# A change to a kernel

A Trainium2 kernel in Tile. Each change is traced through the code before it is run; then its result is given, and at the end why.

## The inputs

From the reference program:

~~~python
D_MODEL = 1024
BATCH = 1
SEQ = 256
DEPTH = 2
HEAD_DIM = 64
N_DIFF_HEADS = 4
DIFF_QK_WIDTH = N_DIFF_HEADS * 2 * HEAD_DIM
DIFF_V_WIDTH = N_DIFF_HEADS * 2 * HEAD_DIM
N_DIL_HEADS = 8
DIL_WIDTH = N_DIL_HEADS * HEAD_DIM
MIX_WIDTH = DIFF_V_WIDTH + DIL_WIDTH
PROJ_WIDTH = 2 * DIFF_QK_WIDTH + DIFF_V_WIDTH + 3 * DIL_WIDTH
DIL_PATTERNS = ((128, 1), (512, 4), (2048, 16))
Q_BLOCK = 128
D_FF = 2816
ROPE_THETA = 10000.0
EPS = 1e-6
SUBLN_EPS = 1e-5
LAMBDA_STD = 0.1
NEG_INF = -1e30
kernel_name = 'hybrid_diffattn_dilated_macaron'
_drawn_inputs = setup_inputs
def setup_inputs(seed: int = 0) -> dict:
    key = jax.random.key(seed)
    ks = jax.random.split(key, 24)
    f32 = jnp.float32
    def nrm(k, shape, scale):
        return jax.random.normal(k, shape, f32) * scale
    def gain(k, shape):
        return 1.0 + 0.02 * jax.random.normal(k, shape, f32)
    return {
        'x': jax.random.normal(ks[0], (BATCH, SEQ, D_MODEL), f32),
        'positions': jnp.arange(SEQ, dtype=jnp.int32),
        'ffn1_norm': gain(ks[1], (DEPTH, D_MODEL)),
        'ffn1_gate': nrm(ks[2], (DEPTH, D_MODEL, D_FF), D_MODEL ** -0.5),
        'ffn1_up': nrm(ks[3], (DEPTH, D_MODEL, D_FF), D_MODEL ** -0.5),
        'ffn1_down': nrm(ks[4], (DEPTH, D_FF, D_MODEL), D_FF ** -0.5),
        'mix_norm': gain(ks[5], (DEPTH, D_MODEL)),
        'w_in': nrm(ks[6], (DEPTH, D_MODEL, PROJ_WIDTH), D_MODEL ** -0.5),
        'lambda_q1': nrm(ks[7], (DEPTH, HEAD_DIM), LAMBDA_STD),
        'lambda_k1': nrm(ks[8], (DEPTH, HEAD_DIM), LAMBDA_STD),
        'lambda_q2': nrm(ks[9], (DEPTH, HEAD_DIM), LAMBDA_STD),
        'lambda_k2': nrm(ks[10], (DEPTH, HEAD_DIM), LAMBDA_STD),
        'subln_gain': gain(ks[11], (DEPTH, 2 * HEAD_DIM)),
        'dil_gain': gain(ks[12], (DEPTH, DIL_WIDTH)),
        'w_out': nrm(ks[13], (DEPTH, MIX_WIDTH, D_MODEL), MIX_WIDTH ** -0.5),
        'ffn2_norm': gain(ks[14], (DEPTH, D_MODEL)),
        'ffn2_gate': nrm(ks[15], (DEPTH, D_MODEL, D_FF), D_MODEL ** -0.5),
        'ffn2_up': nrm(ks[16], (DEPTH, D_MODEL, D_FF), D_MODEL ** -0.5),
        'ffn2_down': nrm(ks[17], (DEPTH, D_FF, D_MODEL), D_FF ** -0.5),
        'final_norm': gain(ks[18], (D_MODEL,)),
    }
def setup_inputs(seed=0):
    import zlib
    import numpy as np
    out = dict(_drawn_inputs(seed))
    spreads = {}
    factors = {'ffn1_norm': 4.203,
     'lambda_q2': 5.68,
     'subln_gain': 19.28,
     'dil_gain': 16.077,
     'ffn2_norm': 6.978,
     'final_norm': 8.395}
    for name, (base, spread) in spreads.items():
        noise = np.random.default_rng([zlib.crc32(name.encode()), seed]).standard_normal(out[name].shape)
        drawn = base * np.exp(spread * noise) if base else spread * noise
        out[name] = __import__('jax').numpy.asarray(drawn.astype(out[name].dtype))
    for name, factor in factors.items():
        out[name] = (out[name] * factor).astype(out[name].dtype)
    return out
~~~

## The kernel

This version passes the check below. Parts that the changes do not touch are left out, as marked.

~~~python
import math
from contextlib import ExitStack
import numpy as np
import concourse.bass as bass
import concourse.tile as tile
from concourse import mybir
from concourse.masks import make_identity
from concourse._compat import with_exitstack
F32 = mybir.dt.float32
F32R = mybir.dt.float32r
BF16 = mybir.dt.bfloat16
I32 = mybir.dt.int32
# ... lines 13 to 16 left out
P = 128
D = 1024
S = 256
DEPTH = 2
DFF = 2816
HD = 64
# ... lines 23 to 25 left out
KD = D // P
KF = DFF // P
NT = S // P
THETA = 10000.0
EPS = 1e-6
SUBLN_EPS = 1e-5
NEG = -1e30
DIL_PATTERNS = ((128, 1), (512, 4), (2048, 16))
MAGIC = float(1.5 * 2**23)
GU = 256
ROOMS = (("A", 4), ("C", 4), ("E", 2), ("F", 2), ("G", 1), ("H", 1), ("B", 4), ("D", 4))
HK = KF // 2
DOWN = [(0, 2)] + [(k, 4) for k in range(2, KF, 4)]
def _two_pi_parts():
    parts, rest = [], 2.0 * math.pi
    for n in (9, 21, 33, 45):
        c = math.floor(rest * 2.0**n) / 2.0**n
        parts.append(c)
        rest -= c
    return parts
@with_exitstack
def trunk_kernel(ctx: ExitStack, tc: tile.TileContext, a: dict, out: bass.AP):
    nc = tc.nc
    V, A, T, G = nc.vector, nc.scalar, nc.tensor, nc.gpsimd
    cpool = ctx.enter_context(tc.tile_pool(name="cpool", bufs=1))
    wpool = ctx.enter_context(tc.tile_pool(name="wpool", bufs=1))
    spool = ctx.enter_context(tc.tile_pool(name="spool", bufs=2))
    big = ctx.enter_context(tc.tile_pool(name="big", bufs=1))
    pp = ctx.enter_context(tc.tile_pool(name="pp", bufs=1, space=PSUM))
    def acc(name):
        return pp.tile([P, 512], F32, tag="acc", name=name, bufs=4)
    def trb(name):
        return pp.tile([P, 512], F32, tag="tr", name=name, bufs=2)
    def scb(name):
        return pp.tile([P, 512], F32, tag="sc", name=name, bufs=2)
# ... lines 61 to 66 stand in the diff
    make_identity(nc, ident)
    xt = cpool.tile([P, NT, D], F32, tag="xt", name="xt")
    x = cpool.tile([P, KD, S], F32, tag="x", name="x")
    expo = cpool.tile([P, 4], F32, tag="expo", name="expo")
# ... lines 71 to 76 stand in the diff
    gains = cpool.tile([P, 6 * KD], F32, tag="gains", name="gains")
    stream = []
    for l in range(DEPTH):
        def ffn_w(gate, up, down, rows):
            for c in range(DFF // GU):
                for kh in range(2):
                    stream.append(("gu", (gate, up), l, c, kh))
            if rows:
                for kp in range(HK):
                    stream.append(("row", down, l, kp))
            else:
                for hf in range(2):
                    for k, n in DOWN:
                        stream.append(("half", down, l, hf, k, n))
        ffn_w("ffn1_gate", "ffn1_up", "ffn1_down", False)
        for c in (3, 4, 0, 1, 5, 2):
            for kh in range(2):
                stream.append(("col", "w_in", l, c, kh))
        for hf in range(2):
            for k in (4, 0):
                stream.append(("half", "w_out", l, hf, k, 4))
# ... lines 98 to 104 stand in the diff
        raw = wpool.tile([P, 2048], F32, tag="raw", name=f"raw{i}", bufs=3)
        n = 2048
        if s[0] == "gu":
            (gate, up), l, c, kh = s[1:]
# ... lines 109 to 114 stand in the diff
                        a[w][l, kh * 512 + k * P:kh * 512 + (k + nk) * P, c * GU:(c + 1) * GU].rearrange(
                            "(k p) c -> p k c", p=P),
                    )
        elif s[0] == "col":
            w, l, c, kh = s[1:]
            nc.sync.dma_start(
                raw.rearrange("p (k c) -> p k c", c=512),
                a[w][l, kh * 512:(kh + 1) * 512, c * 512:(c + 1) * 512].rearrange("(k p) c -> p k c", p=P),
            )
        elif s[0] == "half":
            w, l, hf, k, nk = s[1:]
            n = nk * 512
            nc.sync.dma_start(
                raw[:, :n].rearrange("p (k c) -> p k c", c=512),
                a[w][l, k * P:(k + nk) * P, hf * 512:(hf + 1) * 512].rearrange("(k p) c -> p k c", p=P),
            )
        else:
            w, l, kp = s[1:]
            nc.sync.dma_start(
                raw.rearrange("p (k c) -> p k c", c=D),
                a[w][l, kp * 256:(kp + 1) * 256, :].rearrange("(k p) c -> p k c", p=P),
            )
        raws.extend((raw[:, h * 1024:(h + 1) * 1024], f"{i}{h}") for h in range(n // 1024))
    def split_next():
        while not raws:
            load()
        raw, name = raws.pop(0)
        hi = wpool.tile([P, 1024], F32R, tag="hi", name=f"hi{name}", bufs=8)
        lo = wpool.tile([P, 1024], F32R, tag="lo", name=f"lo{name}", bufs=8)
        split.append((hi, lo))
        return (lambda: A.copy(hi, raw)), (lambda: V.tensor_sub(lo, raw, hi.bitcast(F32)))
    total = sum(s[5] // 2 if s[0] == "half" else 2 for s in stream)
    def take(n):
        while len(split) < state["taken"] + n:
            for f in split_next():
                f()
        state["taken"] += n
        return split[state["taken"] - n:state["taken"]]
    def free(n):
        state["freed"] += n
    def tick(n):
        got = []
        while len(got) < n and len(split) < min(state["freed"] + 8, total):
            got.append(split_next())
        return got
    def ticks(n):
        for one in tick(n):
            for f in one:
                f()
    def mm3(ps, xh, xl, wh, wl, start, stop):
        T.matmul(ps, xh, wh, start=start, stop=False)
        T.matmul(ps, xh, wl, start=False, stop=False)
        T.matmul(ps, xl, wh, start=False, stop=stop)
    def rstd_of(ss, n, eps, w, name):
        ms = spool.tile([P, 4], F32, tag="ms", name=f"ms_{name}", bufs=4)
        r = spool.tile([P, 4], F32, tag="rs", name=f"rs_{name}", bufs=4)
        V.tensor_scalar(ms[:, :w], ss[:, :w], 1.0 / n, eps, op0=ALU.mult, op1=ALU.add)
        G.tensor_tensor(r[:, :w], ms[:, :w], expo[:, :w], ALU.pow)
        return r
    def sumsq(src, n, name):
        ss = spool.tile([P, 4], F32, tag="ss", name=f"ss_{name}", bufs=4)
        junk = spool.tile([P, 512], BF16, tag="junk", name=f"junk_{name}", bufs=1)
        A.activation(junk[:, :n], src, AF.Square, accum_out=ss[:, 0:1])
        return ss
    class Normed:
        def __init__(self, gcol, name):
            self.gcol, self.name = gcol, name
            self.xs = [None] * KD
            self.r = self.row = self.sq = None
        def high(self, k, src):
            g = gains[:, self.gcol + k:self.gcol + k + 1]
            self.xs[k] = big.tile([P, 2, S], F32R, tag=f"xs{k}", name=f"xs{k}_{self.name}")
            A.activation(self.xs[k][:, 0], src, AF.Copy, scale=g)
        def low(self, k, src):
            g = gains[:, self.gcol + k:self.gcol + k + 1]
            xs = self.xs[k]
            V.scalar_tensor_tensor(xs[:, 1], src, g, xs[:, 0].bitcast(F32), op0=ALU.mult, op1=ALU.subtract)
        def square(self, k):
            if self.sq is None:
                self.sq = spool.tile([P, S], F32, tag="sq", name=f"sq_{self.name}", bufs=2)
                A.square(self.sq, x[:, k])
            else:
                one = spool.tile([P, S], F32, tag="sqk", name=f"sq{k}_{self.name}", bufs=2)
                A.square(one, x[:, k])
                G.tensor_add(self.sq, self.sq, one)
        def scale(self):
            if self.r is None:
                ps = trb(f"ssp_{self.name}")
                for t in range(NT):
                    T.matmul(ps[:, 2 * t:2 * t + 1], self.sq[:, t * P:(t + 1) * P], ones[:, 0:1], start=True, stop=True)
                self.r = rstd_of(ps.rearrange("p (t o) -> p t o", o=2)[:, 0:NT, 0], D, EPS, NT, self.name)
        def diag(self):
            self.dg = spool.tile([P, S], F32, tag="diag", name=f"diag_{self.name}", bufs=1)
            for t in range(NT):
                V.tensor_scalar(self.dg[:, t * P:(t + 1) * P], ident, self.r[:, t:t + 1], None, op0=ALU.mult)
        def scale_row(self):
            pr = trb(f"rowp_{self.name}")
            T.matmul(pr[:, :S], ones, self.dg, start=True, stop=True)
            self.row = spool.tile([P, S], F32, tag="row", name=f"row_{self.name}", bufs=2)
            A.copy(self.row, pr[:, :S])
    def mmw(ps, xs, wh, wl, start, stop):
        def low():
            T.matmul(ps[:, :S], wl, xs[:, 0], start=False, stop=False)
        def high():
            T.matmul(ps, wh, xs.rearrange("p j s -> p (j s)"), start=start, stop=stop)
# ... lines 220 to 226 stand in the diff
        def __init__(self, nm):
            self.nm, self.tiles, self.n = nm, [], 0
        def next(self):
            f = len(self.tiles)
            for tag, n in ROOMS:
                if f < n:
                    break
                f -= n
            if f == 0:
                self.cur = room(tag, [n, 2, S], F32R, f"h{tag}_{self.nm}")
            self.tiles.append(self.cur[:, f])
# ... lines 238 to 247 stand in the diff
        def finish(f, psg, psu):
            g = spool.tile([P, S], F32, tag="g", name=f"g{f}_{nm}", bufs=2)
            u = spool.tile([P, S], F32, tag="u", name=f"u{f}_{nm}", bufs=2)
            V.tensor_add(g, psg[:, :S], half_of(psg, f"g{f}_{nm}"))
# ... lines 252 to 262 stand in the diff
            hb = hid.next()
# ... lines 264 to 269 stand in the diff
            for i, (fi, j, ks) in enumerate(ORDERS["whole" if c else first]):
                f = 2 * c + fi
                if (fi, j) not in pss:
                    place = acc
                    if first == "first" and f == 2:
                        place = trb
# ... lines 276 to 299 stand in the diff
                meanwhile[c]()
# ... lines 301 to 307 stand in the diff
                w = take(len(ks) // 2)
                last = gi == len(groups) - 1
                for d in range(4):
                    for i, k in enumerate(ks):
                        hi, lo = w[i // 2]
# ... lines 313 to 347 stand in the diff
            for hf in range(2):
                ps = trb(f"xb{t}{hf}")
                for k in range(4):
                    T.transpose(ps[:, k * P:(k + 1) * P], x[:, hf * 4 + k, t * P:(t + 1) * P], ident)
                A.copy(xt[:, t, hf * 512:(hf + 1) * 512], ps)
    def last_down(hs, nx, gain):
        rh = spool.tile([P, NT], F32, tag="rh", name="rh", bufs=1)
        V.tensor_scalar(rh, nx.r[:, :NT], 0.5, None, op0=ALU.mult)
        accs = [acc(f"dn{n}_last") for n in range(4)] + [scb("dn4_last")]
        pieces = [[(accs[0], 0, 512), (accs[1], 512, 512)],
                  [(accs[2], 0, 512), (accs[3], 512, 256), (accs[4], 768, 256)]]
        for gi, kps in enumerate([(0,)] + [(k, k + 1) for k in range(1, HK, 2)]):
            w = take(2 * len(kps))
            end = kps[-1] == HK - 1
            for t in range(NT):
                tsl = slice(t * P, (t + 1) * P)
                ss = spool.tile([P, 4], F32, tag="ss", name=f"ss_fin{t}", bufs=4) if end else None
                for pi, (ps, c0, n) in enumerate(pieces[t]):
                    ps = ps[:, :n]
                    for i, (hi, lo) in enumerate(w):
                        k = 2 * kps[0] + i
                        mm3(ps, hs[k][:, 0, tsl], hs[k][:, 1, tsl], hi[:, c0:c0 + n], lo[:, c0:c0 + n], k == 0, k == KF - 1)
                    if end:
                        xs = xt[:, t, c0:c0 + n]
                        V.scalar_tensor_tensor(xs, ps, rh[:, t:t + 1], xs, op0=ALU.mult, op1=ALU.add)
                        junk = spool.tile([P, 512], BF16, tag="junk", name=f"junkf{t}{pi}", bufs=1)
                        A.activation(junk[:, :n], xs, AF.Square, accum_out=ss[:, pi:pi + 1])
                        V.tensor_mul(xs, xs, gain[c0 // 512][:, c0 % 512:c0 % 512 + n])
                if end:
                    V.reduce_sum(ss[:, 3:4], ss[:, 0:len(pieces[t])], axis=AX.X)
                    r = rstd_of(ss[:, 3:4], D, EPS, 1, f"fin{t}")
                    V.tensor_scalar(xt[:, t, 0:640], xt[:, t, 0:640], r[:, 0:1], None, op0=ALU.mult)
# ... lines 380 to 393 stand in the diff
        made = []
        def tmp(name):
            made.append(name)
            return rt[:, len(made) - 1]
# ... lines 398 to 434 stand in the diff
        for j in range(2):
            vq = spool.tile([P, HD], F32, tag="lamv", name=f"lamq{l}{j}", bufs=4)
            vk = spool.tile([P, HD], F32, tag="lamv", name=f"lamk{l}{j}", bufs=4)
            nc.sync.dma_start(vq, a[f"lambda_q{j + 1}"][l].partition_broadcast(P))
            nc.sync.dma_start(vk, a[f"lambda_k{j + 1}"][l].partition_broadcast(P))
            pr = spool.tile([P, HD], F32, tag="lamv", name=f"lamp{l}{j}", bufs=4)
            V.tensor_mul(pr, vq, vk)
            V.reduce_sum(d[:, j:j + 1], pr, axis=AX.X)
        e = spool.tile([P, 2], F32, tag="lame", name=f"lame{l}", bufs=2)
        A.activation(e, d, AF.Exp)
        neg = spool.tile([P, 1], F32, tag="lamn", name=f"lamn{l}", bufs=2)
        V.tensor_sub(neg, e[:, 1:2], e[:, 0:1])
        V.tensor_scalar(neg, neg, -lam_init, None, op0=ALU.add)
        return neg
    def mixer(l, nx, cs, consts, nxt):
        nm = f"m{l}"
        lam_init = 0.8 - 0.6 * math.exp(-0.3 * l)
        neglam = lam_of(l, lam_init)
        sg = spool.tile([P, 1], F32, tag="subg", name=f"subg{l}", bufs=2)
        nc.sync.dma_start(sg, a["subln_gain"][l].rearrange("(p o) -> p o", o=1))
        V.tensor_scalar(sg, sg, 1.0 - lam_init, None, op0=ALU.mult)
        dg = spool.tile([P, 512], F32, tag="dilg", name=f"dilg{l}", bufs=1)
        nc.sync.dma_start(dg, a["dil_gain"][l].partition_broadcast(P))
        csr = []
        def tables():
            nx.scale()
            for t in range(NT):
                ck = spool.tile([P, 2, 64], F32, tag=f"ck{t}", name=f"ck{t}_{nm}", bufs=1)
                cq = spool.tile([P, 2, 64], F32, tag=f"cq{t}", name=f"cq{t}_{nm}", bufs=1)
                V.tensor_scalar(ck, cs[:, t], nx.r[:, t:t + 1], None, op0=ALU.mult)
                V.tensor_scalar(cq, ck, HD ** -0.5, None, op0=ALU.mult)
                csr.append((cq, ck))
# ... lines 467 to 482 stand in the diff
            p4 = ps.rearrange("p (h j e) -> p h j e", j=2, e=32)
            ta = spool.tile([P, 8, 64], F32, tag="ra", name=f"ra{fam}{what}{t}_{nm}", bufs=2)
            tb = spool.tile([P, 8, 2, 32], F32, tag="rb", name=f"rb{fam}{what}{t}_{nm}", bufs=1)
            V.tensor_mul(ta, ps.rearrange("p (h e) -> p h e", e=64), c.unsqueeze(1).to_broadcast([P, 8, 64]))
            for j in range(2):
                V.tensor_mul(tb[:, :, j], p4[:, :, 1 - j],
                             s[:, j * 32:(j + 1) * 32].unsqueeze(1).to_broadcast([P, 8, 32]))
            V.tensor_add(ta, ta, tb.rearrange("p h j e -> p h (j e)"))
            def turn_qk():
                tp = trb(f"trq{fam}{what}{t}_{nm}")
# ... lines 493 to 495 left out
                dst = qT if what == "q" else kT
                if not qk[fam]:
                    qk[fam].append(room("A" if fam == "dil" else "D", [4, 4, P], F32, f"qk{fam}_{nm}"))
                o = qk[fam][0][:, 2 * (what == "k") + t]
                A.copy(o, tp.rearrange("p (k c) -> p k c", c=P))
                dst[fam, t] = o
            return turn_qk
        def value(fam, t, ps):
            r = nx.r[:, t:t + 1]
            if fam == "dil":
                v = room("GH"[t], [NH_DIL, HD + 1], F32, f"vdil{t}_{nm}")
                V.memset(v[:, :, HD:HD + 1], 1.0)
                A.activation(v[:, :, 0:HD], ps.rearrange("p (h e) -> p h e", e=HD), AF.Copy, scale=r)
            else:
                if t == 0:
                    v = late_room[0][:, 3].rearrange("p (h e) -> p h e", e=2 * HD)
                else:
                    v = room("F", [NH_DIFF, 2 * HD], F32, f"vdif{t}_{nm}")
                A.activation(v, ps.rearrange("p (h e) -> p h e", e=2 * HD), AF.Copy, scale=r)
            vs[fam, t] = v
        def scores(fam, t):
# ... lines 517 to 520 left out
            er = room("EB"[t], [4 // per * 2, per, nk], F32, f"ex{fam}{t}_{nm}")
            den = spool.tile([P, 8], F32, tag="den", name=f"den{fam}{t}_{nm}", bufs=4)
            for j in range(2):
                for g in range(4 // per):
                    ps = scb(f"sc{fam}{t}{j}{g}_{nm}")
# ... lines 526 to 532 left out
                    sm = spool.tile([P, per, nk], F32, tag="sm", name=f"sm{fam}{t}{j}{g}_{nm}", bufs=2)
                    V.tensor_add(sm, s3, mask[:, (2 - t - 1) * P:].unsqueeze(1).to_broadcast([P, per, nk]))
                    mx = spool.tile([P, 4], F32, tag="mx", name=f"mx{fam}{t}{j}{g}_{nm}", bufs=4)
                    V.tensor_reduce(mx[:, :per], sm, axis=AX.X, op=ALU.max, negate=True)
                    eb = er[:, j * (4 // per) + g]
                    for i in range(per):
                        h = 2 * (g * per + i) + j
                        ex[h] = eb[:, i]
                        A.activation(ex[h], sm[:, i], AF.Exp, bias=mx[:, i:i + 1],
                                     accum_out=den[:, h:h + 1] if fam == "dif" else None)
                    if fam == "dil":
                        V.tensor_mul(eb, eb, consts["mult"][:, (2 - t - 1) * P:].unsqueeze(1).to_broadcast([P, per, nk]))
# ... lines 545 to 556 left out
        def turn_p(fam, t):
# ... lines 558 to 566 left out
            for b in range(0, len(blocks), 4):
                tp = trb(f"trp{fam}{t}{b}_{nm}")
# ... lines 569 to 571 left out
                (A.copy if (b // 4) % 2 == 0 else V.tensor_copy)(o, tp.rearrange("p (k c) -> p k c", c=P))
                for i, (h, kt) in enumerate(blocks[b:b + 4]):
                    PT[fam, t, h, kt] = o[:, i]
        def attend_dif(t):
            ps = scb(f"avf{t}_{nm}")
            p3 = ps.rearrange("p (h e) -> p h e", e=2 * HD)
            for h in range(NH_DIFF):
                for kt in range(t + 1):
                    T.matmul(p3[:, h], PT["dif", t, 2 * h, kt], vs["dif", kt][:, h], start=kt == 0, stop=kt == t)
            rd = dens[t]
            ss = spool.tile([P, 4], F32, tag="ss", name=f"ssf{t}_{nm}", bufs=4)
            junk = spool.tile([P, 512], BF16, tag="junk", name=f"jf{t}_{nm}", bufs=1)
            for h in range(NH_DIFF):
                A.activation(junk[:, :P], p3[:, h], AF.Square, scale=rd[:, 0, h:h + 1], accum_out=ss[:, h:h + 1])
            r = rstd_of(ss, 2 * HD, SUBLN_EPS, 4, f"f{t}_{nm}")
            V.tensor_mul(r, r, rd[:, 0])
            o = spool.tile([P, NH_DIFF, 2 * HD], F32, tag="mo", name=f"mof{t}_{nm}", bufs=2)
            V.tensor_mul(o, p3, r.unsqueeze(2).to_broadcast([P, NH_DIFF, 2 * HD]))
            merge("dif", t, o.rearrange("p h e -> p (h e)"), sg)
        def attend_dil(t):
            o = spool.tile([P, NH_DIL, HD], F32, tag="mo", name=f"mol{t}_{nm}", bufs=2)
            rd = spool.tile([P, NH_DIL], F32, tag="rdl", name=f"rdl{t}_{nm}", bufs=2)
            for g in range(2):
                ps = scb(f"avl{t}{g}_{nm}")
                p3 = ps.rearrange("p (h e) -> p h e", e=P)
                for i in range(4):
                    h = 4 * g + i
                    for kt in range(t + 1):
                        T.matmul(p3[:, i, :HD + 1], PT["dil", t, h, kt], vs["dil", kt][:, h], start=kt == 0, stop=kt == t)
# ... lines 601 to 604 left out
            r = rstd_of(sumsq(of, 512, f"l{t}_{nm}"), 512, EPS, 1, f"l{t}_{nm}")
            V.scalar_tensor_tensor(of, of, r[:, 0:1], dg, op0=ALU.mult, op1=ALU.mult)
            merge("dil", t, of, None)
        def merge(fam, t, o, gain):
            tp = trb(f"trm{fam}{t}_{nm}")
# ... lines 610 to 613 left out
            if t == 0:
                mrg[fam] = room("D" if fam == "dil" else "B", [4, 2, S], F32R, f"mg{fam}_{nm}")
            mh, ml = mrg[fam][:, :, 0, tsl], mrg[fam][:, :, 1, tsl]
            if gain is None:
                A.copy(mh, t3)
                V.tensor_sub(ml, t3, mh.bitcast(F32))
            else:
                A.activation(mh, t3, AF.Copy, scale=gain[:, 0:1])
                V.scalar_tensor_tensor(ml, t3, gain[:, 0:1], mh.bitcast(F32), op0=ALU.mult, op1=ALU.subtract)
# ... lines 623 to 630 stand in the diff
                    later = []
                    for j in jobs:
                        j()
                    jobs = []
                    if what == "v":
                        value(fam, t, ps)
                    else:
                        jobs.append(rope(fam, what, t, ps))
                if what != "v":
                    if what == "k":
                        jobs.append(lambda fam=fam, t=t: (scores(fam, t), later.append(lambda: turn_p(fam, t))))
                if fam == "dil" and what == "v" and t == 1:
                    jobs.append(lambda: attend_dil(0))
                if fam == "dif" and what == "v":
                    if t == 0:
                        jobs.append(lambda: attend_dil(1))
                if t == 1:
                    free(4)
                ticks(2)
        with hot():
            for j in later + jobs:
# ... lines 652 to 694 stand in the diff
                    junk = spool.tile([P, 512], BF16, tag="junk", name=f"junk_in{t}{hf}", bufs=1)
                    A.activation(junk, xt[:, t, hf * 512:(hf + 1) * 512], AF.Square,
# ... lines 697 to 730 stand in the diff
def _constants():
    inv = np.float32(1.0) / (np.float32(THETA) ** (np.arange(0, HD, 2, dtype=np.float32) / np.float32(HD)))
    d = np.arange(P)[:, None] + P - np.arange(2 * P)[None, :]
    mult = np.zeros((P, 2 * P), np.float32)
    for window, dilation in DIL_PATTERNS:
        mult += (d >= 0) & (d <= window) & (d % dilation == 0)
    return {
        "inv": inv.astype(np.float32),
        "mask_dil": np.where(mult > 0, 0.0, NEG).astype(np.float32),
        "mask_dif": np.where(d >= 0, 0.0, NEG).astype(np.float32),
        "mult": mult,
    }
def kernel(**inputs):
# ... lines 744 to 748 left out
    for name, arr in {**given, **_constants()}.items():
# ... lines 750 to 757 left out
~~~

## The check

Each version is built for the chip and then run in the instruction-level simulator with its race detector on. The run must end, and the outputs must be finite and agree with the reference within bounds. A version can fail by a data race, a semaphore race, a deadlock, NaN or inf, wrong values, a read of memory that it has not written, or a refusal by the build. The simulator fills memory that was never written with NaN and refuses most reads of bytes that still belong to an earlier tile. Tile gives a tile its slot at its first write; tiles of one tag take their slots in the order in which the code first writes them, while other ready work may be reordered; a deadlock over slots is found when the kernel is built. The race detector takes semaphore waits and drains, with what follows from them, as order. Queue order serves between TensorE's matmuls and transposes, except in the row-tile case below; on another engine it does not order a compute instruction's write after an earlier compute instruction's read, whatever the distance. It also counts as data races, when nothing orders them, two engines on one PSUM bank and 32-partition quadrant, reads included; two matmuls from different row tiles of one tiling mode into one bank and quadrant; and two Pool instructions in which different Q7 cores both read or both write the same 16 partitions, the cores being counted from each operand's start partition. A wait on an engine's compute instruction covers its earlier compute instructions. Most reads of SBUF or PSUM bytes last written under another tensor's name are refused, padding included.

## Change 1, to the kernel above

~~~diff
--- before.py
+++ after.py
@@ -61,6 +61,13 @@
     def room(tag, shape, dt, name):
         return big.tile([P, *shape], dt, tag=f"room{tag}", name=name)
     ORDERED = {mybir.EngineType.PE, mybir.EngineType.DVE, mybir.EngineType.Activation}
+    region = []
+    def ordered(on):
+        if on:
+            region.append(tc.manual_schedule(engines=ORDERED))
+            region[-1].__enter__()
+        else:
+            region.pop().__exit__(None, None, None)
     def hot(n=400):
         return tc.high_priority(offset=n)
     ident = cpool.tile([P, P], F32, tag="ident", name="ident")
@@ -71,6 +78,7 @@
     V.memset(expo, -0.5)
     ones = cpool.tile([P, P], F32, tag="ones", name="ones")
     V.memset(ones, 1.0)
+    A.copy(ones[:, 0:1], ones[:, 0:1])
     norms = cpool.tile([6 * KD, P], F32, tag="norms", name="norms")
     for i, n in enumerate(("ffn1_norm", "mix_norm", "ffn2_norm")):
         nc.scalar.dma_start(norms[i * 2 * KD:(i + 1) * 2 * KD, :], a[n].rearrange("l (k p) -> (l k) p", p=P))
@@ -98,7 +106,7 @@
         ffn_w("ffn2_gate", "ffn2_up", "ffn2_down", l == DEPTH - 1)
     split, raws = [], []
     state = {"loaded": 0, "taken": 0, "freed": 0}
-    def load():
+    def load(between=None):
         i = state["loaded"]
         state["loaded"] += 1
         s = stream[i]
@@ -109,6 +117,8 @@
             r3 = raw.rearrange("p (k c) -> p k c", c=512)
             nk = 2 if i < 2 else 4
             for k in range(0, 4, nk):
+                if k and between:
+                    between()
                 for j, w in enumerate((gate, up)):
                     nc.sync.dma_start(
                         r3[:, k:k + nk, j * GU:(j + 1) * GU],
@@ -220,7 +230,7 @@
         for f in ((high, low) if start else (low, high)):
             f()
     def half_of(ps, name):
-        o = spool.tile([P, S], F32, tag="half", name=f"half_{name}", bufs=3)
+        o = spool.tile([P, S], F32, tag="half", name=f"half_{name}", bufs=4)
         A.copy(o, ps[:, S:])
         return o
     class Hidden:
@@ -238,10 +248,13 @@
             return self.tiles[-1]
     ORDERS = {
         "whole": [(fi, j, range(KD)) for fi in range(2) for j in range(2)],
-        "late": [(0, 0, range(KD - 1)), (0, 1, range(KD - 1)), (0, 0, range(KD - 1, KD)), (0, 1, range(KD - 1, KD)),
-                 (1, 0, range(KD)), (1, 1, range(KD))],
+        "late": [(fi, j, range(k, k + 4)) for k in (0, 4) for fi in range(2) for j in range(2)],
         "first": [(fi, j, range(k, k + 2)) for k in range(0, KD, 2) for fi in range(2) for j in range(2)],
     }
+    chores = []
+    def chore(n):
+        for _ in range(min(n, len(chores))):
+            chores.pop(0)()
     def up(nx, nm, first, before=None, meanwhile=None):
         hid = Hidden(nm)
         after = []
@@ -252,11 +265,13 @@
             V.tensor_add(u, psu[:, :S], half_of(psu, f"u{f}_{nm}"))
             V.tensor_mul(g, g, nx.row)
             todo = tick(2)
+            chore(2)
             if todo:
                 todo[0][0]()
             A.activation(g, g, AF.Silu)
             if todo:
                 todo[0][1]()
+            chore(2)
             V.tensor_mul(u, u, g)
             if len(todo) > 1:
                 todo[1][0]()
@@ -264,6 +279,7 @@
             A.copy(hb[:, 0], u)
             if len(todo) > 1:
                 todo[1][1]()
+            chore(2)
             V.tensor_sub(hb[:, 1], u, hb[:, 0].bitcast(F32))
         for c in range(DFF // GU):
             w, pss = [], {}
@@ -276,24 +292,29 @@
                     elif (KF - 1 - f) % 3 == 0 and not (first == "first" and f == 0):
                         place = scb
                     pss[fi, j] = place(f"{'gu'[j]}{f}_{nm}")
+                if before and c == 0:
+                    before(i)
                 for k in ks:
-                    if before and c == 0 and (fi, j) == (0, 0):
-                        before(k)
                     if len(w) <= k // 2:
                         w.extend(take(1))
                     hi, lo = w[k // 2]
                     c0 = (k % 2) * 512 + j * GU + fi * P
                     mmw(pss[fi, j], nx.xs[k], hi[:, c0:c0 + P], lo[:, c0:c0 + P], k == 0, k == KD - 1)
-                if c == 0 and fi == 1 and j == 0 and ks[-1] == KD - 1:
+                if ks[-1] != KD - 1:
+                    continue
+                if c == 0 and fi == 1 and j == 0:
+                    nx.scale()
+                if c == 1 and fi == 0 and j == 0:
                     nx.diag()
                     nx.scale_row()
-                if c == 0 and fi == 0 and j == 1 and ks[-1] == KD - 1:
-                    nx.scale()
-                    ticks(2)
-                if j == 1 and ks[-1] == KD - 1:
+                if j == 1:
+                    if f == 0:
+                        ticks(4)
                     after.append((f, pss[fi, 0], pss[fi, 1]))
-                    if len(after) > 1 or f == 1:
-                        finish(*after.pop(0))
+                    if f > 1:
+                        for _ in range(1 if f == 2 else 2):
+                            if len(after) > 1:
+                                finish(*after.pop(0))
                     if fi == 1:
                         free(4)
             if meanwhile and c in meanwhile:
@@ -301,7 +322,6 @@
         finish(*after.pop(0))
         return hid.tiles
     def back(groups, src, nm, evac, nxt):
-        rest = []
         for hf in range(2):
             accs = [(acc, acc, acc, acc, scb, scb, trb, trb)[hf * 4 + d](f"{nm}{hf}{d}") for d in range(4)]
             for gi, ks in enumerate(groups):
@@ -313,35 +333,37 @@
                         c0 = (i % 2) * 512 + d * P
                         mmw(accs[d], src(k), hi[:, c0:c0 + P], lo[:, c0:c0 + P],
                             gi == 0 and i == 0, last and i == len(ks) - 1)
+                if last:
+                    items = [(hf * 4 + d, accs[d]) for d in range(4)]
+                    if hf == 0:
+                        ticks(2)
+                    chain(items, evac, nxt)
+                else:
+                    ticks(3 if len(groups) == 2 else 2)
                 free(len(ks) // 2)
-                if last:
-                    for d in range(4):
-                        rest.append((hf * 4 + d, accs[d]))
-                    if hf == 1:
-                        chain(rest, evac, nxt)
-                else:
-                    if rest:
-                        chain(rest[:2], evac, nxt)
-                        rest = rest[2:]
-                        ticks(1)
-                    else:
-                        ticks(2)
     def chain(items, evac, nxt):
-        prev = None
-        for dt, ps in items:
-            evac(dt, ps)
-            nxt.high(dt, x[:, dt])
-            if prev is not None:
-                nxt.low(prev, x[:, prev])
+        prev = []
+        for p in range(0, len(items), 2):
+            pair = items[p:p + 2]
+            evac(pair)
+            for dt in prev:
+                nxt.square(dt)
+            prev = [dt for dt, _ in pair]
+            for dt in prev:
+                nxt.high(dt, x[:, dt])
+            for dt in prev:
+                nxt.low(dt, x[:, dt])
+        for dt in prev:
             nxt.square(dt)
-            prev = dt
-        nxt.low(prev, x[:, prev])
     def down(hs, nx, nm, nxt):
-        def evac(dt, ps):
-            o = half_of(ps, f"d{dt}_{nm}")
-            V.tensor_add(o, ps[:, :S], o)
-            V.scalar_tensor_tensor(o, o, 0.5, nx.row, op0=ALU.mult, op1=ALU.mult)
-            V.tensor_add(x[:, dt], x[:, dt], o)
+        def evac(pair):
+            os = [half_of(ps, f"d{dt}_{nm}") for dt, ps in pair]
+            for o, (dt, ps) in zip(os, pair):
+                V.tensor_add(o, ps[:, :S], o)
+            for o, (dt, ps) in zip(os, pair):
+                V.scalar_tensor_tensor(o, o, 0.5, nx.row, op0=ALU.mult, op1=ALU.mult)
+            for o, (dt, ps) in zip(os, pair):
+                V.tensor_add(x[:, dt], x[:, dt], o)
         back([range(k, k + n) for k, n in DOWN], lambda k: hs[k], f"dn{nm}", evac, nxt)
     def turned_back():
         for t in range(NT):
@@ -380,14 +402,15 @@
                     A.activation(xt[:, t, 640:], xt[:, t, 640:], AF.Copy, scale=r[:, 0:1])
                     nc.sync.dma_start(out[0, t * P:(t + 1) * P, 0:640], xt[:, t, 0:640])
                     nc.scalar.dma_start(out[0, t * P:(t + 1) * P, 640:], xt[:, t, 640:])
-                    if t == 1:
-                        free(len(w))
-                        ticks(2)
+                ticks(2)
+            free(len(w))
     def rope_tables():
+        def later(f, *args, **kw):
+            chores.append(lambda: f(*args, **kw))
         pi = cpool.tile([P, NT], I32, tag="pi", name="pi")
         nc.sync.dma_start(pi, a["positions"].rearrange("(t p) -> p t", p=P))
         pf = cpool.tile([P, NT], F32, tag="pf", name="pf")
-        V.tensor_copy(pf, pi)
+        later(V.tensor_copy, pf, pi)
         inv = cpool.tile([P, HD // 2], F32, tag="inv", name="inv")
         nc.sync.dma_start(inv, a["inv"].partition_broadcast(P))
         rt = room("E", [5, NT * 2, 32], F32, "rt")
@@ -398,37 +421,37 @@
         ang = tmp("ang")
         for t in range(NT):
             for j in range(2):
-                V.tensor_scalar(ang[:, t * 2 + j], inv, pf[:, t:t + 1], None, op0=ALU.mult)
+                later(V.tensor_scalar, ang[:, t * 2 + j], inv, pf[:, t:t + 1], None, op0=ALU.mult)
         n = tmp("rn")
         for t in range(NT):
             for j in range(2):
-                V.tensor_scalar(n[:, t * 2 + j], ang[:, t * 2 + j], 1.0 / (2 * math.pi), 0.25 if j == 0 else 0.0,
+                later(V.tensor_scalar, n[:, t * 2 + j], ang[:, t * 2 + j], 1.0 / (2 * math.pi), 0.25 if j == 0 else 0.0,
                                 op0=ALU.mult, op1=ALU.add)
-        V.tensor_scalar(n, n, MAGIC, -MAGIC, op0=ALU.add, op1=ALU.add)
+        later(V.tensor_scalar, n, n, MAGIC, -MAGIC, op0=ALU.add, op1=ALU.add)
         nh = tmp("rnh")
-        V.tensor_scalar(nh, n, 1.0 / 4096, MAGIC, op0=ALU.mult, op1=ALU.add)
-        V.tensor_scalar(nh, nh, -MAGIC, None, op0=ALU.add)
+        later(V.tensor_scalar, nh, n, 1.0 / 4096, MAGIC, op0=ALU.mult, op1=ALU.add)
+        later(V.tensor_scalar, nh, nh, -MAGIC, None, op0=ALU.add)
         nl = tmp("rnl")
-        V.scalar_tensor_tensor(nl, nh, -4096.0, n, op0=ALU.mult, op1=ALU.add)
+        later(V.scalar_tensor_tensor, nl, nh, -4096.0, n, op0=ALU.mult, op1=ALU.add)
         for c in _two_pi_parts():
-            V.scalar_tensor_tensor(ang, nh, -4096.0 * c, ang, op0=ALU.mult, op1=ALU.add)
-            V.scalar_tensor_tensor(ang, nl, -c, ang, op0=ALU.mult, op1=ALU.add)
+            later(V.scalar_tensor_tensor, ang, nh, -4096.0 * c, ang, op0=ALU.mult, op1=ALU.add)
+            later(V.scalar_tensor_tensor, ang, nl, -c, ang, op0=ALU.mult, op1=ALU.add)
         for t in range(NT):
-            V.tensor_scalar(ang[:, t * 2], ang[:, t * 2], 0.5 * math.pi, None, op0=ALU.add)
-        V.tensor_scalar(n, ang, 1.0 / (2 * math.pi), MAGIC, op0=ALU.mult, op1=ALU.add)
-        V.tensor_scalar(n, n, -MAGIC, None, op0=ALU.add)
+            later(V.tensor_scalar, ang[:, t * 2], ang[:, t * 2], 0.5 * math.pi, None, op0=ALU.add)
+        later(V.tensor_scalar, n, ang, 1.0 / (2 * math.pi), MAGIC, op0=ALU.mult, op1=ALU.add)
+        later(V.tensor_scalar, n, n, -MAGIC, None, op0=ALU.add)
         two = np.float32(2 * math.pi)
-        V.scalar_tensor_tensor(ang, n, -float(two), ang, op0=ALU.mult, op1=ALU.add)
-        V.scalar_tensor_tensor(ang, n, -(2 * math.pi - float(two)), ang, op0=ALU.mult, op1=ALU.add)
-        V.tensor_scalar(ang, ang, 3.1415925, -3.1415925, op0=ALU.min, op1=ALU.max)
+        later(V.scalar_tensor_tensor, ang, n, -float(two), ang, op0=ALU.mult, op1=ALU.add)
+        later(V.scalar_tensor_tensor, ang, n, -(2 * math.pi - float(two)), ang, op0=ALU.mult, op1=ALU.add)
+        later(V.tensor_scalar, ang, ang, 3.1415925, -3.1415925, op0=ALU.min, op1=ALU.max)
         cs = cpool.tile([P, NT, 2, 64], F32, tag="cs", name="cs")
         tr = tmp("trig")
-        A.activation(tr, ang, AF.Sin)
+        later(A.activation, tr, ang, AF.Sin)
         for t in range(NT):
             for hf in range(2):
-                V.tensor_copy(cs[:, t, 0, hf * 32:(hf + 1) * 32], tr[:, t * 2])
-            V.tensor_scalar(cs[:, t, 1, 0:32], tr[:, t * 2 + 1], -1.0, None, op0=ALU.mult)
-            V.tensor_copy(cs[:, t, 1, 32:64], tr[:, t * 2 + 1])
+                later(V.tensor_copy, cs[:, t, 0, hf * 32:(hf + 1) * 32], tr[:, t * 2])
+            later(V.tensor_scalar, cs[:, t, 1, 0:32], tr[:, t * 2 + 1], -1.0, None, op0=ALU.mult)
+            later(V.tensor_copy, cs[:, t, 1, 32:64], tr[:, t * 2 + 1])
         return cs
     def lam_of(l, lam_init):
         d = spool.tile([P, 2], F32, tag="lamd", name=f"lamd{l}", bufs=2)
@@ -467,16 +490,13 @@
         qT, kT, vs, es, dens, PT, mrg = {}, {}, {}, {}, {}, {}, {}
         qk = {"dil": [], "dif": []}
         late_room = []
-        def project(fam, what, t, w):
-            ps = acc(f"pj{fam}{what}{t}_{nm}")
+        def project(fam, what, t, w, ps=None, ks=range(KD)):
+            ps = ps or acc(f"pj{fam}{what}{t}_{nm}")
             tsl = slice(t * P, (t + 1) * P)
-            for k in range(KD):
+            for k in ks:
                 hi, lo = w[k // 2]
                 sl = slice((k % 2) * 512, (k % 2 + 1) * 512)
                 mm3(ps, nx.xs[k][:, 0, tsl], nx.xs[k][:, 1, tsl], hi[:, sl], lo[:, sl], k == 0, k == KD - 1)
-            if not csr:
-                with hot():
-                    tables()
             return ps
         def rope(fam, what, t, ps):
             c, s = (csr[t][0 if what == "q" else 1][:, j] for j in range(2))
@@ -623,8 +643,13 @@
         jobs, later = [], []
         for fam, what in (("dil", "q"), ("dil", "k"), ("dif", "q"), ("dif", "k"), ("dil", "v"), ("dif", "v")):
             w = take(4)
+            begun = [None] * NT
+            if not csr:
+                begun = [project(fam, what, t, w, None, range(4)) for t in range(NT)]
+                with hot():
+                    tables()
             for t in range(NT):
-                ps = project(fam, what, t, w)
+                ps = project(fam, what, t, w, begun[t], range(4 if begun[t] else 0, KD))
                 with hot():
                     for j in later:
                         j()
@@ -652,43 +677,43 @@
                 j()
             attend_dif(0)
             attend_dif(1)
-        def evac(dt, ps):
-            o = half_of(ps, f"w{dt}_{nm}")
-            V.tensor_add(x[:, dt], ps[:, :S], x[:, dt])
-            V.tensor_add(x[:, dt], x[:, dt], o)
-        with tc.manual_schedule(engines=ORDERED):
-            back((range(4, 8), range(4)), lambda k: mrg["dif" if k < 4 else "dil"][:, k % 4], f"wo{nm}", evac, nxt)
-    for t in range(NT):
-        nc.sync.dma_start(xt[:, t, 0:512], a["x"][0, t * P:(t + 1) * P, 0:512])
+        def evac(pair):
+            os = [half_of(ps, f"w{dt}_{nm}") for dt, ps in pair]
+            for dt, ps in pair:
+                V.tensor_add(x[:, dt], ps[:, :S], x[:, dt])
+            for o, (dt, ps) in zip(os, pair):
+                V.tensor_add(x[:, dt], x[:, dt], o)
+        ordered(True)
+        back((range(4, 8), range(4)), lambda k: mrg["dif" if k < 4 else "dil"][:, k % 4], f"wo{nm}", evac, nxt)
+    def load_x(c0, c1):
+        for t in range(NT):
+            nc.sync.dma_start(xt[:, t, c0:c1], a["x"][0, t * P:(t + 1) * P, c0:c1])
+    load_x(0, 256)
     gp = trb("gainp")
     T.transpose(gp[:, :6 * KD], norms, ident[:6 * KD, :6 * KD])
     A.copy(gains, gp[:, :6 * KD])
-    load()
-    for t in range(NT):
-        nc.sync.dma_start(xt[:, t, 512:], a["x"][0, t * P:(t + 1) * P, 512:])
+    load(lambda: load_x(256, 512))
+    load_x(512, 1024)
     load()
     load()
     nx = Normed(0, "in")
     xin = {}
-    def x_in(k):
-        if k % 2:
-            return
+    def x_in(i):
+        for k in {0: (0, 2), 2: (4,), 4: (6,)}.get(i, ()):
+            x_turn(k)
+    def x_turn(k):
         ps = xin[k] = (trb if k % 4 == 2 else scb)(f"xin{k}")
         for j in range(2):
             for t in range(NT):
                 T.transpose(ps[:, j * S + t * P:j * S + (t + 1) * P], xt[:, t, (k + j) * P:(k + j + 1) * P], ident)
         for j in range(2):
             nx.high(k + j, ps[:, j * S:(j + 1) * S])
-        take_one = split_next() if len(split) <= k // 2 else None
-        if take_one:
-            take_one[0]()
+        todo = split_next()
+        todo[0]()
         for j in range(2):
             nx.low(k + j, ps[:, j * S:(j + 1) * S])
-        if take_one:
-            take_one[1]()
-        if k == KD - 2:
-            for q in range(0, KD, 2):
-                V.tensor_copy(x[:, q:q + 2], xin[q].rearrange("p (j s) -> p j s", s=S))
+        todo[1]()
+        if k == 4:
             ss = spool.tile([P, 4], F32, tag="ss", name="ss_in", bufs=4)
             for t in range(NT):
                 for hf in range(2):
@@ -697,34 +722,37 @@
                                  accum_out=ss[:, 2 * hf + t:2 * hf + t + 1])
             V.tensor_add(ss[:, 0:NT], ss[:, 0:NT], ss[:, NT:])
             nx.r = rstd_of(ss, D, EPS, NT, "in")
+        if k == KD - 2:
+            for q in range(0, KD, 2):
+                (A.copy if q % 4 else V.tensor_copy)(x[:, q:q + 2], xin[q].rearrange("p (j s) -> p j s", s=S))
     cs, consts, gain = [], {}, None
     def rope_consts():
         cs.append(rope_tables())
         for name, w in (("mask_dil", 256), ("mask_dif", 256), ("mult", 256)):
             consts[name] = cpool.tile([P, w], F32, tag=name, name=name)
             nc.sync.dma_start(consts[name], a[name])
+    ordered(True)
     for l in range(DEPTH):
-        with tc.manual_schedule(engines=ORDERED):
-            hs = up(nx, f"f{l}", "late" if l else "first", None if l else x_in, None if l else {2: rope_consts})
-            nxt = Normed((2 + l) * KD, f"m{l}")
-            down(hs, nx, f"f{l}", nxt)
+        hs = up(nx, f"f{l}", "late" if l else "first", None if l else x_in, None if l else {2: rope_consts})
+        nxt = Normed((2 + l) * KD, f"m{l}")
+        down(hs, nx, f"f{l}", nxt)
+        ordered(False)
         nx, nxt = nxt, Normed((4 + l) * KD, f"s{l}")
         mixer(l, nx, cs[0], consts, nxt)
         nx = nxt
         if l + 1 < DEPTH:
-            with tc.manual_schedule(engines=ORDERED):
-                hs = up(nx, f"s{l}", "late")
-                nxt = Normed((l + 1) * KD, f"f{l + 1}")
-                down(hs, nx, f"s{l}", nxt)
+            hs = up(nx, f"s{l}", "late")
+            nxt = Normed((l + 1) * KD, f"f{l + 1}")
+            down(hs, nx, f"s{l}", nxt)
             nx = nxt
         else:
             gain = []
             for hf in range(2):
                 gain.append(spool.tile([P, 512], F32, tag="ra", name=f"gain{hf}", bufs=2))
                 nc.sync.dma_start(gain[hf], a["final_norm"][hf * 512:(hf + 1) * 512].partition_broadcast(P))
-            with tc.manual_schedule(engines=ORDERED):
-                hs = up(nx, f"s{l}", "late", None, {3: turned_back})
-                last_down(hs, nx, gain)
+            hs = up(nx, f"s{l}", "late", None, {3: turned_back})
+            last_down(hs, nx, gain)
+    ordered(False)
 _INS = ['x', 'positions', 'ffn1_norm', 'ffn1_gate', 'ffn1_up', 'ffn1_down', 'mix_norm', 'w_in', 'lambda_q1',
         'lambda_k1', 'lambda_q2', 'lambda_k2', 'subln_gain', 'dil_gain', 'w_out', 'ffn2_norm', 'ffn2_gate',
         'ffn2_up', 'ffn2_down', 'final_norm']
~~~

### Trace

1. The hunks, in order.
 - `ordered(on)` opens and closes `tc.manual_schedule(engines=ORDERED)` by hand.
 - `A.copy(ones[:, 0:1], ones[:, 0:1])` is new.
 - `load(between)` can run a call between the two halves of a raw load.
 - Tag `half` goes from 3 to 4 bufs.
 - "late" becomes eight entries; list `chores` and `chore(n)` appear.
 - `finish` gains three `chore(2)` calls.
 - `up` calls `before(i)` per entry, moves `scale`, `diag` and `scale_row`, and delays `finish` (PSUM tags acc, tr, sc).
 - `back`, `chain` and both `evac` work in pairs.
 - `last_down` moves its `free` and `ticks`.
 - `rope_tables` defers its compute through `later`; it uses `rt` in tag roomE, plus `pf` and `cs`.
 - `project` takes partial k ranges.
 - `load_x`, `x_in` and `x_turn` change the start.
 - The main loop keeps one ordered region from w_out through the following FFNs.

2. The copy of `ones` reads a column written by `V.memset(ones, 1.0)` and writes the same values on ScalarE. It is an SBUF operand with prior bytes under that name. It closes there.

3. Raw loads: `load(lambda: load_x(256, 512))` has `nk = 2`, so the k loop visits 0 and 2, and `between` runs once. `load_x(0, 256)`, that call and `load_x(512, 1024)` cover all 1024 columns of `xt`. Every column is written before the transposes.

4. Start of `up` with "first". Entry i=0 runs `x_turn(0)` and `x_turn(2)`, i=2 runs `x_turn(4)`, i=4 runs `x_turn(6)`. Does `xs[k]` exist when read? Entries 0 to 3 use k 0 and 1, entries 4 to 7 use k 2 and 3, entries 8 to 11 use k 4 and 5, and the rest use 6 and 7. All are made earlier. Four `split_next` calls give four pairs, which `take(1)` consumes in order. `ticks(4)` at f=0 brings the total to 8, the limit `freed + 8` with freed 0. Tags hi and lo have 8 bufs, so this holds.

5. PSUM slots at the start. Tag tr: gainp, xin2, xin6, then g2, rowp, u2, with 2 bufs. xin2 and xin6 are released by the x copies at `k == KD - 2`. At c=1, fi=0, j=0, `scale_row()` allocates rowp after g2's matmuls. Is u2 blocked? rowp's only reader is `A.copy(self.row, pr[:, :S])`, traced before u2, so its slot returns. Tag acc: f=0 and f=1 take four; f=4 is next. `finish(0)` runs at f=2 and `finish(1)` at f=3, both before f=4. Closed.

6. Order of finishes. c=0 appends f=0 and f=1 with no finish. At f=2, `range(1)` finishes 0. At f=3, `range(2)` finishes 1 and 2, leaving [3]. At f=4 finish 3 runs, at f=5 finish 4. After c=2, `meanwhile[c]()` runs `rope_consts`, which fills `chores`. At f=6 finish 5 runs, at f=7 finish 6, at f=8 finish 7, at f=9 finish 8. One finish runs per f from here.

7. How many chores are there? pf 1; ang 4 (2 to 5); n 4 (6 to 9); magic 1 (10); nh 2 (11, 12); nl 1 (13); four parts of 2 pi times two, 8 (14 to 21); the half pi adds 2 (22, 23); n 2 (24, 25); ang 2 (26, 27); clip 1 (28); Sin 1 (29); cs copies 8 (30 to 37). The total is 37. Each finish runs 3 × 2 = 6, so all are done by the seventh finish after filling, f=11. The layer has 22 values of f, so `cs` is complete before the mixer. The question whether `cs` is read unwritten closes.

8. The deferred work uses `rt = room("E", [5, NT * 2, 32], F32, "rt")`, and `room` allocates from `big`, which has `bufs=1`. Who else holds roomE in that window? `Hidden.next` walks ROOMS: A holds tiles 0 to 3, C holds 4 to 7, E holds 8 and 9. With `len(self.tiles) == 8` the loop subtracts 4 and 4, reaches E with f=0, and calls `room("E", ...)` for a fresh tile. That happens in `finish(8)`.

9. Which chores are done by then? Finish 5 runs 1 to 6, finish 6 runs 7 to 12, finish 7 runs 13 to 18. In finish 8 the first `chore(2)` runs 19 and 20 and the second runs 21 and 22. Then `hb = hid.next()` and `A.copy(hb[:, 0], u)` make the first write of the new roomE tile. The third `chore(2)` comes after: chore 23 writes `ang[:, 2]`, chore 24 writes `n` from `ang`. Chores 25 to 37 belong to finishes 9, 10 and 11. So 15 accesses to `rt` are traced after the first write of its successor in a single slot.

10. Does the order make this a cycle? `rt` has its slot from chore 2, in finish 5. The slot is given back only when every accessor of `rt` has run, Sin (29) and the readers of `tr` (30 to 37) included. `A.copy(hb[:, 0], u)` waits for that. The loop is inside `ordered(True)`, with Activation and DVE both in ORDERED. On ScalarE, `later(A.activation, tr, ang, AF.Sin)` is traced behind that copy. On VectorE, `V.tensor_sub(hb[:, 1], u, hb[:, 0].bitcast(F32))` needs the copy, and chores 25 onward stand behind it. Neither engine can pass, so the wait closes on itself on every schedule.

11. Could the old order have had the same cycle? There `rope_tables` emitted all 37 operations at the end of c=2, before f=8 could be finished. The release of `rt` depended only on earlier instructions. The deferral alone creates the cycle.

12. Could another tile rule spare it, such as `rt` first written after the hidden tile? No: chore 2 is in finish 5, three finishes before. Could `chores` drain elsewhere? `chore(` is called only in `finish`, at 6 per call.

13. Remaining places. `down` and `chain`: `evac` makes two `half` tiles per pair with 4 bufs, and `nxt.square` runs after each pair's x is final. `back` frees after ticks, and `ticks` is bounded by `freed + 8`, so no pair is asked for beyond the slots. In `project`, `begun` holds two acc tiles while `tables()` calls `nx.scale()` on a tr tile; start is at k == 0 and stop at k == 7 across the two calls, in separate banks. The half tag grows by 1 KiB per partition, and the space total cannot be formed from the printed lines. `finish` with the "late" order frees its sc slots at f=2, before f=3 takes them.

14. The weight: steps 8 to 10 give a slot cycle between `rt` and the hidden tile in roomE, independent of timing and met while the first layer's first FFN is scheduled. No earlier certain fault was found. The forecast is a deadlock reported at build.

Verdict before the run: it deadlocks (chance of passing: 3 in 100).

### Result

The version deadlocked.

~~~text
DeadlockException: Deadlock detected!
Tile dilg1_7002 (needed by I-7003, InstDMACopy from kernel.py::480) is waiting for a slot of tag 'dilg' of pool 'spool' (bufs=1); all of that tag's slots are held by dilg0_2108.
Tile hE_f0_794 (needed by I-795, InstTensorCopy from kernel.py::279) is waiting for a slot of tag 'roomE' of pool 'big' (bufs=1); all of that tag's slots are held by rt_535.
Tile raw15_1031 (needed by I-1032, InstDMACopy from kernel.py::123) is waiting for a slot of tag 'raw' of pool 'wpool' (bufs=3); all of that tag's slots are held by raw12_843, raw13_907, raw14_972.
If the tiles on a line above must be live at the same time, raise bufs= for their tag or give some of them another tag.
  line 782, in kernel: with tile.TileContext(nc) as tc:
~~~

## Trying a fix

Steps 8 to 10 already found this fault. The line for hE_f0_794 is its hidden tile: the copy I-795 waits for roomE, held by rt_535, whose later chores follow finish(8). The dilg and raw lines name other waits, likely consequences of it.

~~~diff
--- before.py
+++ after.py
@@ -414,5 +414,5 @@
         inv = cpool.tile([P, HD // 2], F32, tag="inv", name="inv")
         nc.sync.dma_start(inv, a["inv"].partition_broadcast(P))
-        rt = room("E", [5, NT * 2, 32], F32, "rt")
+        rt = room("B", [5, NT * 2, 32], F32, "rt")
         made = []
         def tmp(name):
~~~

Hidden tiles reach roomB only at finish(14), since A, C, E, F, G and H hold f 0 to 13. The 37 chores end in finish(11), so every access to rt is traced before its successor. rt takes 2560 bytes per partition and roomB's hidden tile 8192, so no space is added. Deferral stays whole. The main risk is a second fault in the reordered PSUM, half or split work, which the deadlock hid. Chance of passing: 86 in 100.

The patched version passed the check.

The run confirms that moving `rt` to roomB removes the slot deadlock and that the version passes; the patched version was not run on a chip. The patch cures the fault and keeps the deferral whole, at the price that roomB's first hidden tile now waits for `rt`. "whose later chores follow finish(8)" is loose at its edge: chores 23 and 24 run inside finish(8), after the copy. roomD, first taken in finish(18), would serve too.

## Why change 1 failed

The deciding rule is that a tile takes its slot at its first write, and the slot returns only after all its accessors; with one slot, no accessor may stand, on an engine whose order is fixed, behind the next tile's first write or behind an instruction that depends on that write. Chores 23 and 24 are traced after the copy but stand before `V.tensor_sub` on VectorE, so they alone would not close the cycle; Sin on ScalarE and the VectorE chores from 25 on do. The rule comes from the settled behaviour of Tile, the order from the code. Before the change, every table operation was emitted at the end of c=2, ahead of any hidden tile in that room.

On a chip. The build stops while the instructions are being ordered, so no program exists and nothing reaches a chip.

The trace in hindsight. Steps 8 to 10 decided it and hold. The recount agrees with the trace's numbers, and the run confirms that the doubt in step 12 was rightly closed. Steps 4, 5 and 13 named no second fault, and the patched version, which differs only in the room of `rt`, shows that the rest of change 1, including the new PSUM and `half` slot use, meets the check. The raw15 and dilg1 waits were not named in the trace; both are gone with the first fault.

To carry over. When a change defers the operations of a tile into later calls under a fixed engine order, find the first write of the tile that needs its slot next, and check whether any deferred operation stands behind that write, or behind an instruction that depends on it, on an ordered engine.
